# A change to a kernel

A Trainium2 kernel in raw Bass. Each change is traced through the code before it is run; then its result is given, and at the end why.

## The inputs

From the reference program:

~~~python
D_MODEL = 1024
BATCH = 1
SEQ = 512
DEPTH = 2
N_MIXERS = 2
N_HEADS = 16
HEAD_DIM = D_MODEL // N_HEADS
ATTN_WIDTH = N_HEADS * HEAD_DIM
Q_BLOCK = 128
CONV_WIDTH = D_MODEL
CONV_TAPS = 3
PLE_DIM = 256
N_ATTN_LAYERS = (DEPTH + 1) // 2
N_CONV_LAYERS = DEPTH // 2
ATTN_IN_COLS = 4 * ATTN_WIDTH + N_HEADS
CONV_IN_COLS = 4 * CONV_WIDTH
RMS_EPS = 1e-6
kernel_name = "fox_shortconv_interleaved_hybrid"
_drawn_inputs = setup_inputs
def setup_inputs(seed: int = 0) -> dict:
    key = jax.random.key(seed)
    ks = jax.random.split(key, 16)
    f32 = jnp.float32
    d = D_MODEL
    x = jax.random.normal(ks[0], (BATCH, SEQ, d), f32)
    p = jax.random.normal(ks[1], (DEPTH, BATCH, SEQ, PLE_DIM), f32)
    attn_w_in = jax.random.normal(ks[2], (N_ATTN_LAYERS, d, ATTN_IN_COLS), f32) * d ** -0.5
    attn_b_f = jax.random.uniform(ks[3], (N_ATTN_LAYERS, N_HEADS), f32, 1.0, 4.0)
    attn_w_out = jax.random.normal(ks[4], (N_ATTN_LAYERS, ATTN_WIDTH, d), f32) * ATTN_WIDTH ** -0.5
    conv_w_in = jax.random.normal(ks[5], (N_CONV_LAYERS, d, CONV_IN_COLS), f32) * d ** -0.5
    conv_kernel = jax.random.normal(ks[6], (N_CONV_LAYERS, CONV_TAPS, CONV_WIDTH), f32) * CONV_TAPS ** -0.5
    conv_w_out = jax.random.normal(ks[7], (N_CONV_LAYERS, CONV_WIDTH, d), f32) * CONV_WIDTH ** -0.5
    norm_pre = 1.0 + 0.05 * jax.random.normal(ks[8], (DEPTH, d), f32)
    norm_post = 1.0 + 0.05 * jax.random.normal(ks[9], (DEPTH, d), f32)
    pe_norm = 1.0 + 0.05 * jax.random.normal(ks[10], (DEPTH, d), f32)
    pe_w_gate = jax.random.normal(ks[11], (DEPTH, d, d), f32) * d ** -0.5
    pe_w_proj = jax.random.normal(ks[12], (DEPTH, PLE_DIM, d), f32) * PLE_DIM ** -0.5
    return {"x": x, "p": p,
            "attn_w_in": attn_w_in, "attn_b_f": attn_b_f, "attn_w_out": attn_w_out,
            "conv_w_in": conv_w_in, "conv_kernel": conv_kernel, "conv_w_out": conv_w_out,
            "norm_pre": norm_pre, "norm_post": norm_post,
            "pe_norm": pe_norm, "pe_w_gate": pe_w_gate, "pe_w_proj": pe_w_proj}
def setup_inputs(seed=0):
    import zlib
    import numpy as np
    out = dict(_drawn_inputs(seed))
    spreads = {}
    factors = {'pe_norm': 5.23}
    for name, (base, spread) in spreads.items():
        noise = np.random.default_rng([zlib.crc32(name.encode()), seed]).standard_normal(out[name].shape)
        drawn = base * np.exp(spread * noise) if base else spread * noise
        out[name] = __import__('jax').numpy.asarray(drawn.astype(out[name].dtype))
    for name, factor in factors.items():
        out[name] = (out[name] * factor).astype(out[name].dtype)
    return out
~~~

## The kernel

This version passes the check below. Parts that the changes do not touch are left out, as marked.

~~~python
from contextlib import ExitStack
import numpy as np
import concourse.bass as bass
from concourse import mybir
F32 = mybir.dt.float32
F32R = mybir.dt.float32r
ALU = mybir.AluOpType
ACT = mybir.ActivationFunctionType
P = 128
SEQ = 512
D = 1024
KT = D // P
TT = SEQ // P
HEADS = 16
DH = D // HEADS
PAIRS = HEADS // 2
PLE = 256
PLE_KT = PLE // P
TAPS = 3
EPS = 1e-6
MASKED = -1e30
RING = 4
RAW = 2
LOGIT_BUFS = 4
PT_STEP = (TT - 1) * P
PLE_STEPS = KT // 2
WIDE = 2
STEP_QKVZ = 0
TAIL_STEPS = 2 * (KT - 1) + PLE_STEPS
STEP_OUT = [STEP_QKVZ + 4 * PAIRS, STEP_QKVZ + 4 * PAIRS + TAIL_STEPS + 4 * KT]
STEP_PLE = [s + KT - 1 for s in STEP_OUT]
STEP_GATE = [s + PLE_STEPS for s in STEP_PLE]
STEP_CONV = STEP_OUT[0] + TAIL_STEPS
SLOT_QKVZ = 0
SLOT_OUT = [SLOT_QKVZ + 4 * PAIRS, SLOT_QKVZ + 4 * PAIRS + 6 * KT]
SLOT_GATE = [s + KT for s in SLOT_OUT]
SLOT_CONV = SLOT_GATE[0] + KT
SLOTS = SLOT_GATE[1] + KT
PLE_AFTER = [6, 8]
F_PART = 32
TR_BANKS = 3
SUM_IN_PSUM = 3
USE_V = 0
USE_T = -8
ACT_H = [0, 3 * KT]
ACT_U = [KT, 4 * KT]
ACT_G = [2 * KT, 5 * KT]
SCORE_AT = {0: 0, 1: 1, 2: 2, 3: 3, 6: 4, 7: 5, 8: 6, 9: 7}
TRANSPOSE_AT = {3: 0, 4: 1, 5: 2, 6: 3, 9: 4, 10: 5, 11: 6, 12: 7}
PV_AT = {8: 0, 13: 1}
SUM_AT = {9: 0, 14: 1}
WEIGHTS_AT = 2
V_AT = 14
GROUPS = 16
PLE_COPY_AT = {1: [0], 2: [1], 3: [3]}
PLE_COPY_BEHIND = {2: [2]}
P_AT = 4
NORM_AFTER = KT - 3
SQUARES_AT = {0: [0], 2: [1], 4: [2], 6: [3]}
SUMS_AT = {4: [1], 6: [2], 7: [3, 4, 5, 6, 7]}
SQUARE_BANKS = 4
TURN_0_WEIGHTS = {5: [0], 8: [1], 14: [2, 3]}
WARM = 11
LO_TILES = 2
def wait(eng, sem, count):
    if not isinstance(count, int) or count > 0:
        eng.wait_ge(sem, count)
def stream(slot):
    return slot + sum(slot > s + after for s in SLOT_OUT for after in PLE_AFTER)
def ple_stream(l, k):
    return stream(SLOT_OUT[l] + PLE_AFTER[k]) + 1
def tile_step(first, m):
    return first + m - (m > WIDE)
def trunk(nc, xT_in, pT_in, weights, f_in, b_f_in, pre_in, post_in, pe_in, taps_in, outT):
    negc_dram = nc.dram_tensor("negc_scratch", [HEADS, SEQ], F32).ap()
    ctx = ExitStack()
    with ctx:
        def sb(name, shape, dt=F32, at=ctx):
            return at.enter_context(nc.sbuf_tensor(name, shape, dt))
        def sem(name):
            return ctx.enter_context(nc.semaphore(name))
        xT = sb("xT", [P, KT, SEQ])
        act_hi = [sb(f"act{i}_hi", [P, KT, SEQ], F32R) for i in range(2)]
        act_lo = [sb(f"act{i}_lo", [P, KT, SEQ], F32R) for i in range(2)]
        w_raw = [sb(f"w_raw{i}", [P, KT, P]) for i in range(RAW)]
        w_hi = [sb(f"w_hi{i}", [P, KT, P], F32R) for i in range(RING)]
        w_lo = [sb(f"w_lo{i}", [P, KT, P], F32R) for i in range(RING)]
        ident = sb("ident", [P, P])
# ... lines 89 to 154 left out
        ps_pj = [ctx.enter_context(nc.psum_tensor(f"ps_pj{i}", [P, SEQ], F32)) for i in range(2)]
        ps_sc = [ctx.enter_context(nc.psum_tensor(f"ps_sc{i}", [P, SEQ], F32)) for i in range(2)]
        ps_tr = [ctx.enter_context(nc.psum_tensor(f"ps_tr{i}", [P, SEQ], F32)) for i in range(TR_BANKS)]
        ps_o = ctx.enter_context(nc.psum_tensor("ps_o", [P, SEQ], F32))
# ... lines 159 to 169 left out
        pj_done = sem("pj_done")
# ... lines 171 to 191 left out
        q_hi_done = sem("q_hi_done")
        q_lo_done = sem("q_lo_done")
        k_hi_done = sem("k_hi_done")
        qk_ready = sem("qk_ready")
        v_hi_done = sem("v_hi_done")
        z_tanh_done = sem("z_tanh_done")
# ... lines 198 to 219 left out
        g_scaled = sem("g_scaled")
        x_new = sem("x_new")
        v_self = sem("v_self")
        g_tanh = sem("g_tanh")
# ... lines 224 to 228 left out
        def count(c, per, m0, jj):
            return c + per * m0 + 2 * per * jj
        def halved(c, per, m0, jj):
            return (c + per * m0) // 2 + per * jj
        def tr_uses(c, m0, jj):
            return c // TR_BANKS + 9 // TR_BANKS * (m0 + 2 * jj)
        def last_step(slot):
            for l in range(2):
                for first_slot, first in ((SLOT_OUT[l], STEP_OUT[l]), (SLOT_GATE[l], STEP_GATE[l])):
                    m = slot - first_slot
                    if 0 <= m < KT:
                        return tile_step(first, m - (m == WIDE))
            return slot + (TAIL_STEPS - 2 * KT) * (slot >= SLOT_CONV)
        def parts(l, m):
            n = 2 if l == 1 and m == KT - 1 else 1
            return [slice(i * SEQ // n, (i + 1) * SEQ // n) for i in range(n)]
        def causal(pt, i):
            part = pt[:, i * P:i * P + PT_STEP * (i + 1)]
            return part.rearrange("p (k c) -> p k c", c=PT_STEP)[:, :, 0:P]
        @block.sync
        def _(sp):
            def load_slot(slot, place):
                wait(sp, w_ready, slot - RAW + 1)
                src = weights[bass.ds(slot, 1), :, :].rearrange("o p (k c) -> p (o k) c", c=P)
                sp.dma_start(w_raw[place % RAW][:], src).then_inc(w_loaded[place % RAW], 16)
            def load_bias(a, h):
                wait(sp, logit_ready, 8 * a - 8 + 4 * h + 4)
                for i in range(TT):
                    n = (i + 1) * P
                    row = negc_dram[bass.ds(2 * a + h, 1), 0:n]
                    sp.dma_start(bias[h][:, i, 0:n], row.to_broadcast([P, n])).then_inc(bias_loaded[h], 16)
            for k in range(KT):
                sp.dma_start(xT[:, k, :], xT_in[k]).then_inc(x_loaded[k], 16)
                if k == 0:
                    sp.dma_start(g_pre[:], pre_in).then_inc(g_loaded[0], 16)
                    sp.dma_start(f_raw[:], f_in).then_inc(f_loaded, 16)
                    load_slot(0, 0)
            load_slot(1, 1)
            sp.dma_start(b_f[:], b_f_in).then_inc(g_loaded[1], 16)
            load_slot(2, 2)
            load_slot(3, 3)
            sp.wait_ge(f_chain, 1)
            sp.dma_start(negc_dram, f_negc[:]).then_inc(negc_stored, 16)
            sp.wait_ge(negc_stored, 16)
            load_bias(0, 1)
            load_slot(4, 4)
            load_slot(5, 5)
            load_slot(6, 6)
            sp.dma_start(g_post[:], post_in).then_inc(g_loaded[2], 16)
            sp.dma_start(g_pe[:], pe_in).then_inc(g_loaded[3], 16)
            sp.dma_start(taps[:], taps_in).then_inc(g_loaded[4], 16)
            for slot in range(7, 10):
                load_slot(slot, slot)
            def turn(m):
                load_bias(m, 0)
                load_slot(6 + 4 * m, 6)
                load_slot(7 + 4 * m, 7)
                load_bias(m, 1)
                load_slot(8 + 4 * m, 8)
                load_slot(9 + 4 * m, 9)
            with sp.Fori(1, PAIRS) as m:
                turn(m)
            after = stream(SLOT_CONV) + RAW
            for slot in range(6 + 4 * PAIRS, after):
                load_slot(slot, slot)
                if slot == 7 + 4 * PAIRS:
                    sp.wait_ge(act_ready, ACT_U[0] + KT)
                    sp.dma_start(p_in[:], pT_in[0]).then_inc(p_loaded, 16)
            with sp.Fori(0, KT) as m:
                for j in range(4):
                    load_slot(4 * m + after + j, after + j)
            sp.wait_ge(p_ready, 1)
            sp.dma_start(p_in[:], pT_in[1]).then_inc(p_loaded, 16)
            for slot in range(after + 4 * KT, stream(SLOTS)):
                load_slot(slot, slot)
            for m in range(KT):
                for i, tokens in enumerate(parts(1, m)):
                    sp.wait_ge(x_new, 3 * KT + m + i + 1)
                    sp.dma_start(outT[m, :, tokens], xT[:, m, tokens]).then_inc(stored, 16)
            sp.wait_ge(stored, 16 * (KT + 1))
# ... lines 309 to 321 left out
            def weight_lo(slot, place):
                pool.wait_ge(w_hi_done, slot + stream(place) - place + 1)
                if place in [slot + 4 for slot in SLOT_GATE]:
                    pool.wait_ge(w_ready, stream(place))
                for k in range(0, KT, LO_TILES):
                    tiles = slice(k, k + LO_TILES)
                    last = nc.gpsimd.tensor_tensor(w_lo[place % RING][:, tiles], w_raw[stream(place) % RAW][:, tiles],
                                                   w_hi[place % RING][:, tiles], ALU.subtract)
                last.then_inc(w_ready, 1)
            def mask_rows(a, h):
                pool.wait_ge(bias_loaded[h], 64 * a + 64 * h)
                for i in range(TT):
                    diagonal = bias[h][:, i, i * P:(i + 1) * P]
                    nc.gpsimd.tensor_tensor(diagonal, diagonal, future, ALU.add).then_inc(bias_ready[h], 1)
            def turn(m):
                weight_lo(3 + 4 * m, 3)
                weight_lo(4 + 4 * m, 4)
                mask_rows(m, 0)
                weight_lo(5 + 4 * m, 5)
                weight_lo(6 + 4 * m, 6)
                mask_rows(m, 1)
# ... lines 343 to 355 left out
            def add_square(n):
                if n % KT > 0:
                    pool.wait_ge(sq_ready, n - n // KT)
                    pool.wait_ge(acc_done, n)
                    nc.gpsimd.tensor_tensor(acc[:], acc[:], sq[n % 2][:], ALU.add).then_inc(acc_done, 1)
# ... lines 361 to 372 left out
        def _(act):
            def weight_hi(slot, place):
                position = stream(place)
                act.wait_ge(w_loaded[position % RAW], 16 * (position // RAW + 1) + (16 // RAW) * (slot - place))
                if place >= RING:
                    act.wait_ge(pj_done, last_step(place - RING) + 1 + (slot - place))
                nc.scalar.copy(w_hi[place % RING][:], w_raw[position % RAW][:]).then_inc(w_hi_done, 1)
            def ple_weight_hi(l, k):
                position = ple_stream(l, k)
                act.wait_ge(w_loaded[position % RAW], 16 * (position // RAW + 1))
                nc.scalar.copy(w_ple_hi[:, k], w_raw[position % RAW][:].rearrange("p k c -> p (k c)")
                               ).then_inc(w_hi_done, 1)
            def log_exp_tables():
                nc.scalar.preload_act_table_set("natural_log_exp_and_others")
            def x_square(n):
                out = x_acc if n == 0 else ps_square[(n - 1) % SQUARE_BANKS]
                wait(act, x_sum, n - SQUARE_BANKS)
                nc.scalar.activation(out[:], xT[:, n, :], ACT.Square).then_inc(x_sq_act, 1)
            log_exp_tables()
            act.wait_ge(g_loaded[0], 16)
            for k in range(KT):
                act.wait_ge(x_loaded[k], 16)
                nc.scalar.activation(act_hi[0][:, k, :], xT[:, k, :], ACT.Copy, scale=g_pre[:, 0, k:k + 1]
                                     ).then_inc(act_hi_done, 1)
                if k == 0:
                    act.wait_ge(f_loaded, 16)
                    nc.scalar.copy(f_w[:, :, 0:F_PART], f_raw[:]).then_inc(f_hi_done, 1)
                for n in SQUARES_AT.get(k, []):
                    x_square(n)
            act.wait_ge(w_hi_done, 1)
            weight_hi(1, 1)
            for n in range(4, KT):
                x_square(n)
            def norm_scale(n, out, power=-0.5):
                act.wait_ge(ms_done, n + 1)
                nc.scalar.activation(ln_ms[:], ps_o[:], ACT.Ln, bias=EPS).then_inc(ln_done, 1)
                act.wait_ge(ln_done, n + 1)
                nc.scalar.activation(out, ln_ms[:], ACT.Exp, scale=power).then_inc(rs_ready, 1)
            def acc_round(n):
                act.wait_ge(acc_done, KT * n)
                nc.scalar.copy(acc_hi[:], acc[:]).then_inc(acc_hi_done, 1)
            def norm_keep():
                nc.scalar.activation(rs[:], ln_ms[:], ACT.Exp, scale=-0.5).then_inc(rs_kept, 1)
            act.wait_ge(f_done, 1)
            nc.scalar.copy(f_half[:], ps_sc[0][F_PART:F_PART + HEADS, :]).then_inc(f_half_done, 1)
            norm_scale(0, rs[:])
            weight_hi(2, 2)
            act.wait_ge(g_loaded[1], 16)
            act.wait_ge(f_scaled, 1)
            nc.scalar.activation(f_abs[:], f_x[1][:], ACT.Abs, bias=b_f[:]).then_inc(f_act, 1)
            act.wait_ge(f_act, 1)
            nc.scalar.activation(f_ln[:], f_abs[:], ACT.Exp, scale=-1.0).then_inc(f_act, 1)
            act.wait_ge(f_act, 2)
            nc.scalar.activation(f_ln[:], f_ln[:], ACT.Ln, bias=1.0).then_inc(f_act, 1)
            nc.scalar.preload_act_table(ACT.Tanh)
            def score_exp(u, m0, jj):
                act.wait_ge(logit_ready, count(u + 1 - 8, 8, m0, jj))
                b, n = u % LOGIT_BUFS, (u % TT + 1) * P
                nc.scalar.activation(logit[b][:, 0:n], logit[b][:, 0:n], ACT.Exp, scale=-1.0, bias=nmax[:, b:b + 1],
                                     accum_out=rsum[:, b:b + 1]).then_inc(exp_done, 1)
            def pt_round(u, m0, jj):
                n = USE_T + 9 * m0 + u
                act.wait_ge(tr_done, count(USE_T + u + 1, 9, m0, jj))
                if u % TT == 0:
                    wait(act, pv_done, count(u // TT - 2, 2, m0, jj))
                i = u % TT
                nc.scalar.copy(causal(pt_hi, i), ps_tr[n % TR_BANKS][:, 0:(i + 1) * P].rearrange("p (k c) -> p k c", c=P)
                               ).then_inc(pt_hi_done, 1)
            def head_half(h, m0, jj):
                act.wait_ge(pv_done, count(h - 1, 2, m0, jj))
                wait(act, o_free, count(h + 1 - 4, 2, m0, jj))
                own, other = slice(h * DH, h * DH + DH), slice(DH - h * DH, 2 * DH - h * DH)
                nc.scalar.copy(o_half[own, :], ps_o[other, :]).then_inc(o_half_done, 1)
            def turn(m0, jj, project, attend):
                m = m0 + 2 * jj
                b = m0 % 2
                s = STEP_QKVZ + 4 * m0
                for g in range(GROUPS):
                    if attend and g in TRANSPOSE_AT:
                        pt_round(TRANSPOSE_AT[g], m0, jj)
                    if attend and g in SCORE_AT:
                        score_exp(SCORE_AT[g], m0, jj)
                    if g == 1 and attend:
                        act.wait_ge(pj_free[(s - 1) % 2], halved(STEP_QKVZ - 1, 4, m0, jj) + 1)
                        nc.scalar.activation(z_tanh[:], scaled[1][:], ACT.Tanh, scale=0.5
                                             ).then_inc(z_tanh_done, 1)
                    if g in (4, 5) and project:
                        h = g - 4
                        act.wait_ge(pj_free[s % 2], halved(STEP_QKVZ, 4, m0, jj) + 1)
                        for r in range(2):
                            last = nc.scalar.copy(q_hi[b][h][r * DH:r * DH + DH, :], scaled[0][h * DH:h * DH + DH, :])
                        last.then_inc(q_hi_done, 1)
                    if g == 8 and project:
                        act.wait_ge(pj_free[(s + 1) % 2], halved(STEP_QKVZ + 1, 4, m0, jj) + 1)
                        for h in range(2):
                            own = slice(h * DH, h * DH + DH)
                            last = nc.scalar.copy(k_st[b][h][own, :], scaled[1][own, :])
                        last.then_inc(k_hi_done, 1)
                    if g == WEIGHTS_AT and not project:
                        weight_hi(SLOT_OUT[0] + 3, SLOT_OUT[0] + 3)
                    if g % 4 == WEIGHTS_AT and project and attend:
                        weight_hi(count(3 + g // 4, 4, m0, jj), 3 + 4 * m0 + g // 4)
                    if attend and g in SUM_AT:
                        head_half(SUM_AT[g], m0, jj)
                    if g == V_AT and project:
                        n = USE_V
                        act.wait_ge(tr_done, count(USE_V + 1, 9, m0, jj))
# ... lines 480 to 484 left out
                        last.then_inc(v_hi_done, 1)
                    if not attend:
                        for j in TURN_0_WEIGHTS.get(g, []):
                            weight_hi(3 + j, 3 + j)
                    if attend and g == GROUPS - 1:
                        act.wait_ge(u_ready, m)
                        nc.scalar.copy(act_hi[1][:, bass.ds(m - 1, 1), :], o_u[:].rearrange("p (o c) -> p o c", o=1)
# ... lines 492 to 500 left out
            def square(n, src):
                if n == 2 * KT:
                    act.wait_ge(g_scaled, WIDE + 1)
                    nc.scalar.activation(ps_wide[:], src, ACT.Square).then_inc(acc_done, 1)
                elif n % KT == 0:
                    act.wait_ge(ms_done, n // KT + 1)
                    nc.scalar.activation(acc[:], src, ACT.Square).then_inc(acc_done, 1)
                else:
                    wait(act, acc_done, n - 1)
                    nc.scalar.activation(sq[n % 2][:], src, ACT.Square).then_inc(sq_ready, 1)
            for l in range(2):
                a_g, a_h = act_hi[l], act_hi[1 - l]
                log_exp_tables()
                if l == 1:
                    weight_hi(SLOT_OUT[l] + 3, SLOT_OUT[l] + 3)
                for m in range(KT):
                    s = tile_step(STEP_OUT[l], m)
                    if m == WIDE:
                        act.wait_ge(wide_done, 2 * l + 1)
                        bank = ps_wide
# ... lines 521 to 524 left out
                    if m == 0:
                        act.wait_ge(g_loaded[2], 16)
                    last = nc.scalar.activation(yT[:, m, :], bank[:], ACT.Copy, scale=g_post[:, l, m:m + 1])
                    if m != WIDE:
                        last.then_inc(pj_free[s % 2], 1)
                    if m < KT - 1:
                        weight_hi(SLOT_OUT[l] + m + 4, SLOT_OUT[l] + m + 4)
                    if m + 4 in PLE_AFTER:
                        ple_weight_hi(l, PLE_AFTER.index(m + 4))
                    if m == P_AT:
                        act.wait_ge(p_loaded, 16 * l + 16)
                        nc.scalar.copy(p_hi[:], p_in[:]).then_inc(p_hi_done, 1)
                weight_hi(SLOT_GATE[l] + 3, SLOT_GATE[l] + 3)
                norm_scale(3 * l + 1, ps_o[:])
                act.wait_ge(g_loaded[3], 16)
                def ple_copy(m):
                    s = STEP_PLE[l] + m
                    act.wait_ge(pj_done, s + 1)
                    nc.scalar.copy(pleT[:, m, :], ps_pj[s % 2][:]).then_inc(pj_free[s % 2], 1)
                for m in range(KT):
                    act.wait_ge(x_new, 2 * KT * l + m + 1)
                    nc.scalar.activation(a_g[:, m, :], xT[:, m, :], ACT.Copy, scale=g_pe[:, l, m:m + 1]
                                         ).then_inc(act_hi_done, 1)
                    for tile in PLE_COPY_AT.get(m, []):
                        ple_copy(tile)
                    square(3 * KT * l + KT + m, xT[:, m, :])
                    for tile in PLE_COPY_BEHIND.get(m, []):
                        ple_copy(tile)
                acc_round(3 * l + 2)
                def gate_copy(m):
                    wait(act, g_scaled, (WIDE + 1) * l)
                    s = STEP_GATE[l] + m
                    act.wait_ge(pj_done, s + 1)
                    nc.scalar.copy(g_raw[m][:], ps_pj[s % 2][:]).then_inc(pj_free[s % 2], 1)
                def gate_weight(m):
                    if m < KT + 3 * (l == 0):
                        weight_hi(SLOT_GATE[l] + m, SLOT_GATE[l] + m)
                gate_copy(0)
                gate_copy(1)
# ... lines 564 to 566 left out
                def gate_next(m):
                    if l == 0 and m >= 0:
                        act.wait_ge(x_new, KT + m + 1)
                        nc.scalar.activation(a_h[:, m, :], xT[:, m, :], ACT.Copy, scale=g_pre[:, 1, m:m + 1]
                                             ).then_inc(act_hi_done, 1)
                        square(2 * KT + m, xT[:, m, :])
                for m in range(KT):
# ... lines 574 to 576 left out
                    for i, tokens in enumerate(parts(l, m)):
                        if m <= WIDE:
                            act.wait_ge(g_scaled, (WIDE + 1) * l + m + 1)
                        else:
                            s = tile_step(STEP_GATE[l], m) + i
                            act.wait_ge(pj_free[s % 2], s // 2 + 1)
                        nc.scalar.activation(t_b[m % 2][:, tokens], t_a[m % 2][:, tokens], ACT.Tanh, scale=0.5
                                             ).then_inc(g_tanh, 1)
                    gate_next(m - 1)
# ... lines 586 to 590 left out
                if l == 0:
# ... lines 592 to 595 left out
                    with act.Fori(0, KT) as m:
                        for j in range(4):
                            slot = SLOT_CONV + 3 + j
                            weight_hi(4 * m + slot, slot)
                        sz = STEP_CONV + 3
                        act.wait_ge(pj_free[sz % 2], sz // 2 + 1 + 2 * m)
                        nc.scalar.activation(cv_t[:], cv_z[:], ACT.Tanh, scale=0.5).then_inc(cz_tanh, 1)
                        act.wait_ge(cv_self, 6 * m + 6)
                        nc.scalar.copy(act_hi[0][:, bass.ds(m, 1), :], cv_z[:].rearrange("p (o c) -> p o c", o=1)
                                       ).then_inc(act_hi_done, 1)
        @block.vector
        def _(dve):
            for k in range(KT):
                dve.wait_ge(act_hi_done, k + 1)
                nc.vector.scalar_tensor_tensor(act_lo[0][:, k, :], xT[:, k, :], g_pre[:, 0, k:k + 1],
                                               act_hi[0][:, k, :], ALU.mult, ALU.subtract
                                               ).then_inc(act_ready, 1)
                if k == 0:
                    dve.wait_ge(w_loaded[0], 16)
                    nc.vector.tensor_copy(w_hi[0][:], w_raw[0][:]).then_inc(w_hi_done, 1)
                for n in SUMS_AT.get(k, []):
                    dve.wait_ge(x_sq_act, n + 1)
                    wait(dve, x_sum, n - 1)
                    nc.vector.tensor_tensor(x_acc[:], ps_square[(n - 1) % SQUARE_BANKS][:], x_acc[:], ALU.add
                                            ).then_inc(x_sum, 1)
            dve.wait_ge(f_half_done, 1)
            nc.vector.tensor_tensor(f_x[0][:], ps_sc[0][0:HEADS, :], f_half[:], ALU.add).then_inc(f_sum, 1)
            dve.wait_ge(rs_ready, 1)
            dve.wait_ge(f_sum, 1)
            nc.vector.tensor_tensor(f_x[1][:], f_x[0][:], rs[0:HEADS, :], ALU.mult).then_inc(f_scaled, 1)
            dve.wait_ge(g_loaded[1], 16)
            dve.wait_ge(f_scaled, 1)
            nc.vector.tensor_scalar(f_min[:], f_x[1][:], b_f[:], 0.0, ALU.add, ALU.min).then_inc(f_floor, 1)
            def forget_sums():
                dve.wait_ge(f_floor, 1)
                dve.wait_ge(f_act, 3)
                nc.vector.tensor_tensor_scan(f_negc[:], f_ln[:], f_min[:], 0.0, ALU.add, ALU.subtract
                                             ).then_inc(f_chain, 1)
            def first_bias():
                dve.wait_ge(consts, 5)
                dve.wait_ge(negc_wide, 1)
                for i in range(TT):
                    n = (i + 1) * P
                    nc.vector.scalar_tensor_tensor(bias[0][:, i, 0:n], ps_negc[:, 0:n], float(D), mask[:, SEQ - n:SEQ],
                                                   ALU.mult, ALU.add).then_inc(bias_ready[0], 1)
            def score_logits(u, m0, jj):
                h, i, b, n = u // TT, u % TT, u % LOGIT_BUFS, (u % TT + 1) * P
                dve.wait_ge(sc_done, count(u + 1 - 8, 8, m0, jj))
                if i == 0:
                    dve.wait_ge(bias_ready[h], count(0, 4, m0, jj))
                if u >= LOGIT_BUFS:
                    dve.wait_ge(tr_done, count(USE_T + u - 4 + 1, 9, m0, jj))
                else:
                    wait(dve, tr_done, count(USE_T - 9 + u + 4 + 1, 9, m0, jj))
                nc.vector.memset(gap[:, b:b + 1], 0.0)
                nc.vector.tensor_tensor_reduce(out=logit[b][:, 0:n], in0=ps_sc[u % 2][:, 0:n], in1=bias[h][:, i, 0:n],
                                               scale=-1.0, scalar=3e38, op0=ALU.add, op1=ALU.min,
                                               accum_out=nmax[:, b:b + 1]).then_inc(logit_ready, 1)
            def normalise(u, m0, jj):
                b, n = u % LOGIT_BUFS, (u % TT + 1) * P
                dve.wait_ge(exp_done, count(u + 1 - 8, 8, m0, jj))
                nc.vector.reciprocal(rrec[:, b:b + 1], rsum[:, b:b + 1]).then_inc(rec_done, 1)
                dve.wait_ge(rec_done, count(u + 1 - 8, 8, m0, jj))
                nc.vector.tensor_scalar(logit[b][:, 0:n], logit[b][:, 0:n], rrec[:, b:b + 1], None, ALU.mult
                                        ).then_inc(prob_ready, 1)
            def pt_rest(u, m0, jj):
                n, i = USE_T + 9 * m0 + u, u % TT
                dve.wait_ge(pt_hi_done, count(u + 1 - 8, 8, m0, jj))
                nc.vector.tensor_tensor(causal(pt_lo, i), ps_tr[n % TR_BANKS][:, 0:(i + 1) * P].rearrange("p (k c) -> p k c", c=P),
                                        causal(pt_hi, i), ALU.subtract).then_inc(tr_free[n % TR_BANKS], 1)
            def head_sum(h, m0, jj):
                dve.wait_ge(o_half_done, count(h - 1, 2, m0, jj))
                own = slice(h * DH, h * DH + DH)
                nc.vector.tensor_tensor(o_u[own, :], ps_o[own, :], o_half[own, :], ALU.add).then_inc(o_free, 1)
            def turn(m0, jj, project, attend):
                m = m0 + 2 * jj
                b = m0 % 2
                s = STEP_QKVZ + 4 * m0
                def scale(j):
                    bank = (s + j) % 2
                    dve.wait_ge(pj_done, count(STEP_QKVZ + j + 1, 4, m0, jj))
                    nc.vector.scalar_tensor_tensor(scaled[j % 2][:], ps_pj[bank][:], DH ** -0.5 if j == 0 else 1.0,
                                                   rs[:], ALU.mult, ALU.mult).then_inc(pj_free[bank], 1)
                for g in range(GROUPS):
                    if g == 0 and attend:
                        scale(-1)
                    if g == 4 and project:
                        scale(0)
                    if g == 4 and not attend:
                        scale(1)
                        forget_sums()
                    if g == 11 and not attend:
                        first_bias()
                    if g == 8 and project and attend:
                        scale(1)
                    if g == 12 and project:
                        dve.wait_ge(q_lo_done, m + 1)
                        scale(2)
                    if attend and g in SCORE_AT:
                        score_logits(SCORE_AT[g], m0, jj)
                    if attend and g - 1 in SCORE_AT:
                        normalise(SCORE_AT[g - 1], m0, jj)
                    if attend and g in TRANSPOSE_AT:
                        pt_rest(TRANSPOSE_AT[g], m0, jj)
                    if g == 2 and attend:
                        dve.wait_ge(z_tanh_done, m)
                        nc.vector.scalar_tensor_tensor(z_silu[:], z_tanh[:], 1.0, scaled[1][:], ALU.add, ALU.mult)
                    if g in (5, 6) and project:
                        h = g - 5
                        dve.wait_ge(q_hi_done, count(h + 1, 2, m0, jj))
                        for r in range(2):
                            part = slice(h * DH, h * DH + DH)
                            last = nc.vector.tensor_tensor(q_lo[b][h][r * DH:r * DH + DH, :], scaled[0][part, :],
                                                           q_hi[b][h][part, :], ALU.subtract)
                        if h == 1:
                            last.then_inc(q_lo_done, 1)
                    if g in (9, 10) and project:
                        h = g - 9
                        dve.wait_ge(k_hi_done, m + 1)
                        own, other = slice(h * DH, h * DH + DH), slice(DH - h * DH, 2 * DH - h * DH)
                        last = nc.vector.tensor_tensor(k_st[b][h][other, :], scaled[1][own, :],
                                                       k_st[b][h][own, :], ALU.subtract)
                        if h == 1:
                            last.then_inc(qk_ready, 1)
                    if attend and g - 1 in SUM_AT:
                        head_sum(SUM_AT[g - 1], m0, jj)
                    if attend and g == GROUPS - 1:
                        dve.wait_ge(o_free, count(0, 2, m0, jj))
                        nc.vector.scalar_tensor_tensor(o_u[:], o_u[:], 0.5, z_silu[:], ALU.mult, ALU.mult
                                                       ).then_inc(u_ready, 1)
                    if g == GROUPS - 1 and project:
                        n = USE_V
                        dve.wait_ge(v_hi_done, m + 1)
# ... lines 729 to 733 left out
                        last.then_inc(tr_free[n % TR_BANKS], 1)
                    if attend and g == GROUPS - 1:
                        dve.wait_ge(act_hi_done, m + KT)
                        tile = bass.ds(m - 1, 1)
# ... lines 738 to 746 left out
            def add_square(n):
                if n % KT > 0:
                    dve.wait_ge(sq_ready, n - n // KT)
                    dve.wait_ge(acc_done, n)
                    total = ps_wide if n // KT + 1 == SUM_IN_PSUM else acc
                    out = acc if n % KT == KT - 1 else total
                    nc.vector.tensor_tensor(out[:], total[:], sq[n % 2][:], ALU.add).then_inc(acc_done, 1)
            def chain(ins):
                ins.then_inc(v_self, 1)
                chained[0] += 1
                return chained[0]
            def acc_rest(n):
                dve.wait_ge(acc_hi_done, n)
                nc.vector.tensor_tensor(acc_lo[:], acc[:], acc_hi[:], ALU.subtract).then_inc(acc_lo_done, 1)
            for l in range(2):
                a_g, a_h = (act_hi[l], act_lo[l]), (act_hi[1 - l], act_lo[1 - l])
                def weight_lo(position, lo, hi):
                    dve.wait_ge(w_hi_done, position + 1)
                    dve.wait_ge(w_ready, position)
                    raw = w_raw[position % RAW][:].rearrange("p k c -> p (k c)")
                    nc.vector.tensor_tensor(lo, raw, hi, ALU.subtract).then_inc(w_ready, 1)
                def slot_lo(slot):
                    lo, hi = (w[slot % RING][:].rearrange("p k c -> p (k c)") for w in (w_lo, w_hi))
                    weight_lo(stream(slot), lo, hi)
# ... lines 771 to 785 left out
                for m in range(-1, KT + 1):
                    if 0 <= m < KT:
                        dve.wait_ge(v_self, links[m])
                        nc.vector.tensor_tensor(xT[:, m, :], xT[:, m, :], t_a[m % 2][:], ALU.add).then_inc(x_new, 1)
                    if m > 0:
                        dve.wait_ge(act_hi_done, ACT_G[l] + m)
# ... lines 792 to 799 left out
                def gate_rest(m):
                    if l == 0 and m >= 0:
                        dve.wait_ge(act_hi_done, ACT_H[1] + m + 1)
                        nc.vector.scalar_tensor_tensor(a_h[1][:, m, :], xT[:, m, :], g_pre[:, 1, m:m + 1],
                                                       a_h[0][:, m, :], ALU.mult, ALU.subtract
                                                       ).then_inc(act_ready, 1)
                        add_square(2 * KT + m)
                def gate_scale(m, i=0):
                    if m < WIDE:
                        s = STEP_GATE[l] + m
                        dve.wait_ge(pj_free[s % 2], s // 2 + 1)
                        nc.vector.tensor_tensor(t_a[m][:], g_raw[m][:], ps_o[:], ALU.mult).then_inc(g_scaled, 1)
                    elif m == WIDE:
                        dve.wait_ge(rs_kept, 2 * l + 1)
                        dve.wait_ge(wide_done, 2 * l + 2)
                        nc.vector.tensor_tensor(t_a[m % 2][:], ps_wide[:], rs[:], ALU.mult).then_inc(g_scaled, 1)
                    else:
                        s = tile_step(STEP_GATE[l], m) + i
                        tokens = parts(l, m)[i]
                        dve.wait_ge(pj_done, s + 1)
                        nc.vector.tensor_tensor(t_a[m % 2][:, tokens], ps_pj[s % 2][:, tokens], rs[:, tokens],
                                                ALU.mult).then_inc(pj_free[s % 2], 1)
                gate_scale(0)
                for m in range(KT):
                    whole = len(parts(l, m)) == 1
                    if m == 0:
                        gate_scale(1)
                    elif m > 1 and whole:
                        gate_scale(m)
                    gate_rest(m - 2)
                    ple = pleT[:, m, :] if m < PLE_STEPS else ps_ple[m - PLE_STEPS][:]
                    gated = t_a[m % 2] if m < PLE_STEPS else ps_ple[m - PLE_STEPS]
                    for i, tokens in enumerate(parts(l, m)):
                        if not whole:
                            gate_scale(m, i)
                        dve.wait_ge(g_tanh, KT * l + m + i + 1)
                        link = chain(nc.vector.scalar_tensor_tensor(gated[:, tokens], t_b[m % 2][:, tokens], 1.0,
                                                                    ple[:, tokens], ALU.add, ALU.mult))
                        dve.wait_ge(v_self, link)
                        nc.vector.scalar_tensor_tensor(xT[:, m, tokens], gated[:, tokens], 0.5, xT[:, m, tokens],
                                                       ALU.mult, ALU.add).then_inc(x_new, 1)
                gate_rest(KT - 2)
                gate_rest(KT - 1)
                if l == 1:
                    continue
                acc_rest(2)
                nc.vector.memset(cv_w[:, 0:TAPS - 1], 0.0).then_inc(cv_pad, 1)
                dve.wait_ge(rs_ready, 4)
                dve.wait_ge(cv_pad, 1)
                dve.wait_ge(g_loaded[4], 16)
                with dve.Fori(0, KT) as m:
                    s = [STEP_CONV + j for j in range(4)]
                    bank = [ps_pj[i % 2] for i in s]
                    dve.wait_ge(pj_done, 4 * m + s[0] + 1)
# ... lines 854 to 887 left out
        def _(pe):
            def products(bank, place, a, ks, first, last, w=None, tokens=slice(0, SEQ)):
                for k in ks:
                    w_h = w_hi[place % RING][:, k, :] if w is None else w[k][0]
                    w_l = w_lo[place % RING][:, k, :] if w is None else w[k][1]
                    out = bank[:, tokens]
                    nc.tensor.matmul(out, w_h, a[0][:, k, tokens], start=k == first, stop=False)
                    nc.tensor.matmul(out, w_h, a[1][:, k, tokens], start=False, stop=False)
                    end = nc.tensor.matmul(out, w_l, a[0][:, k, tokens], start=False, stop=k == last)
                return end
            act0, act1 = (act_hi[0], act_lo[0]), (act_hi[1], act_lo[1])
            def transposes(n, tiles):
                for t, tile in enumerate(tiles):
                    last = nc.tensor.transpose(ps_tr[n % TR_BANKS][:, t * P:(t + 1) * P], tile, ident[:])
                last.then_inc(tr_done, 1)
            def norm_mean(n):
                pe.wait_ge(acc_done, KT * n)
                nc.tensor.matmul(ps_o[:], mean_f[:], acc[:], start=True, stop=True).then_inc(ms_done, 1)
            def split_mean(n):
                pe.wait_ge(mean_rounded, 1)
                pe.wait_ge(acc_lo_done, n)
                nc.tensor.matmul(ps_o[:], mean_r[:], acc_hi[:], start=True, stop=False)
                nc.tensor.matmul(ps_o[:], mean_r[:], acc_lo[:], start=False, stop=True).then_inc(ms_done, 1)
            def first_hi(j, ks):
                pe.wait_ge(w_hi_done, SLOT_QKVZ + j + 1)
                for k in ks:
                    w = w_hi[(SLOT_QKVZ + j) % RING][:, k, :]
                    bank = ps_pj[(STEP_QKVZ + j) % 2]
                    nc.tensor.matmul(bank[:], w, act_hi[0][:, k, :], start=k == 0, stop=False)
                    nc.tensor.matmul(bank[:], w, act_lo[0][:, k, :], start=False, stop=False)
            def first_lo(j):
                pe.wait_ge(w_ready, SLOT_QKVZ + j + 1)
                for k in range(KT):
                    end = nc.tensor.matmul(ps_pj[(STEP_QKVZ + j) % 2][:], w_lo[(SLOT_QKVZ + j) % RING][:, k, :],
                                           act_hi[0][:, k, :], start=False, stop=k == KT - 1)
                end.then_inc(pj_done, 1)
            pe.wait_ge(consts, 3)
            for _ in range(WARM):
                nc.tensor.matmul(ps_pj[1][:, 0:P], mean_f[:], mean_f[:], start=True, stop=True)
            pe.wait_ge(f_ready, 1)
            for k in range(KT):
                pe.wait_ge(act_ready, k + 1)
                nc.tensor.matmul(ps_sc[0][0:2 * F_PART, :], f_w[:, k, :], act_hi[0][:, k, :], start=k == 0, stop=False)
                end = nc.tensor.matmul(ps_sc[0][0:2 * F_PART, :], f_w[:, k, :], act_lo[0][:, k, :], start=False,
                                       stop=k == KT - 1)
                if k == KT - 1:
                    end.then_inc(f_done, 1)
                first_hi(0, [k])
            first_hi(1, range(KT))
            pe.wait_ge(x_sum, KT - 1)
            nc.tensor.matmul(ps_o[:], mean_f[:], x_acc[:], start=True, stop=True).then_inc(ms_done, 1)
            first_lo(0)
            first_lo(1)
            pe.wait_ge(pj_free[0], 1)
            first_hi(2, range(KT))
            pe.wait_ge(f_chain, 1)
            nc.tensor.matmul(ps_negc[:], mean_f[0:1, :], f_negc[0:1, :], start=True, stop=True).then_inc(negc_wide, 1)
            first_lo(2)
            pe.wait_ge(pj_free[1], 1)
            first_hi(3, range(KT))
            pe.wait_ge(pj_free[0], 2)
            transposes(USE_V, [scaled[0][:, t * P:(t + 1) * P] for t in range(TT)])
            first_lo(3)
            def turn(m0, jj, project, attend):
                b = m0 % 2
                for g in range(GROUPS):
                    j = g // 4
                    s = STEP_QKVZ + 4 * m0 + j
                    if attend and g in TRANSPOSE_AT:
                        u = TRANSPOSE_AT[g]
                        pe.wait_ge(prob_ready, count(u + 1 - 8, 8, m0, jj))
                        wait(pe, tr_free[(USE_T + u) % TR_BANKS], tr_uses(USE_T + u, m0, jj))
                        transposes(USE_T + u, [logit[u % LOGIT_BUFS][:, k * P:(k + 1) * P] for k in range(u % TT + 1)])
                    if g == V_AT and project:
                        sv = STEP_QKVZ + 4 * m0 + 2
                        pe.wait_ge(pj_free[sv % 2], halved(STEP_QKVZ + 2, 4, m0, jj) + 1)
                        wait(pe, tr_free[USE_V % TR_BANKS], tr_uses(USE_V, m0, jj))
                        transposes(USE_V, [scaled[0][:, t * P:(t + 1) * P] for t in range(TT)])
                    if attend and g in SCORE_AT:
                        u = SCORE_AT[g]
                        h, i = u // TT, u % TT
                        if g == 0:
                            pe.wait_ge(qk_ready, count(0, 1, m0, jj))
                        if m0 == 1 and g == 0:
                            pe.wait_ge(f_sum, 1)
# ... lines 973 to 976 left out
                        nc.tensor.matmul(ps_sc[u % 2][:, keys], q_lo[1 - b][h][:, queries], k_st[1 - b][h][:, keys],
                                         start=False, stop=True).then_inc(sc_done, 1)
                    if project:
                        if g % 4 == 0:
                            pe.wait_ge(w_ready, count(SLOT_QKVZ + j + 1, 4, m0, jj))
# ... lines 982 to 984 left out
                        if g % 4 == 3:
                            end.then_inc(pj_done, 1)
                    elif not project and g < 2 * (KT - 1):
                        j, k = g // (KT - 1), g % (KT - 1)
                        s = STEP_OUT[0] + j
# ... lines 990 to 994 left out
                        products(ps_pj[s % 2], SLOT_OUT[0] + j, act1, [k], 0, KT - 1)
                    if attend and g in PV_AT:
                        h = PV_AT[g]
                        n = USE_T + 4 * h + 3
# ... lines 999 to 1012 left out
            def weights_ready(slot, more=0):
                pe.wait_ge(w_ready, stream(slot) + 1 + more)
            def step(s, slot, a, tiles, tokens_in_turn=(slice(0, SEQ),), between={}):
                weights_ready(slot)
                for i, tokens in enumerate(tokens_in_turn):
                    bank = (s + i) % 2
                    pe.wait_ge(pj_free[bank], (s + i) // 2)
                    for k in range(KT):
                        if k in between:
                            between[k]()
                        pe.wait_ge(act_ready, tiles + k + 1)
                        end = products(ps_pj[bank], slot, a, [k], 0, KT - 1, tokens=tokens)
                    end.then_inc(pj_done, 1)
            def side_by_side(s, slot, a, tiles, wide=False, between={}, from_k=0, lead=False):
                def part(k, j):
                    pe.wait_ge(act_ready, tiles + k + 1)
                    if j == 1 and k in between:
                        between[k]()
                    if k == 0:
                        weights_ready(slot + j)
                        pe.wait_ge(pj_free[(s + j) % 2], (s + j) // 2)
                    end = products(ps_pj[(s + j) % 2], slot + j, a, [k], 0, KT - 1)
                    if k == KT - 1:
                        end.then_inc(pj_done, 1)
                if lead:
                    part(from_k, 0)
                for k in range(from_k, KT):
                    if not lead:
                        part(k, 0)
                    elif k < KT - 1:
                        part(k + 1, 0)
                    part(k, 1)
                    if wide:
                        if k == 0:
                            weights_ready(slot + WIDE)
                        end = products(ps_wide, slot + WIDE, a, [k], 0, KT - 1)
                        if k == KT - 1:
                            end.then_inc(wide_done, 1)
            for l in range(2):
                a_u, a_g = (act1, act0) if l == 0 else (act0, act1)
                if l == 0:
                    weights_ready(SLOT_OUT[l] + WIDE)
                    products(ps_wide, SLOT_OUT[l] + WIDE, a_u, range(KT - 1), 0, KT - 1)
                side_by_side(STEP_OUT[l], SLOT_OUT[l], a_u, ACT_U[l], True, from_k=(KT - 1) * (1 - l), lead=l == 1)
                for m in range(WIDE + 1, KT):
                    step(tile_step(STEP_OUT[l], m), SLOT_OUT[l] + m, a_u, ACT_U[l])
                pe.wait_ge(p_ready, l + 1)
                pe.wait_ge(w_ready, ple_stream(l, PLE_KT - 1) + 1)
                def ple_tile(bank, m):
                    w = [(w_ple_hi[:, k, m * P:(m + 1) * P], w_ple_lo[:, k, m * P:(m + 1) * P])
                         for k in range(PLE_KT)]
                    for k in range(PLE_KT):
                        if m == NORM_AFTER and k == 1:
                            norm_mean(3 * l + 1)
                        end = products(bank, 0, (p_hi, p_lo), [k], 0, PLE_KT - 1, w)
                    return end
# ... lines 1069 to 1075 left out
                split_mean(2 * l + 1)
                for m in range(WIDE + 1, KT):
                    step(tile_step(STEP_GATE[l], m), SLOT_GATE[l] + m, a_g, ACT_G[l], parts(l, m))
                if l == 0:
                    side_by_side(STEP_CONV, SLOT_CONV, act1, ACT_H[1],
                                 between={KT - 3: lambda: split_mean(2)}, lead=True)
                    def conv_steps(m, js):
                        for j in js:
                            s, slot = STEP_CONV + j, SLOT_CONV + j
                            weights_ready(slot, 4 * m)
                            pe.wait_ge(pj_free[s % 2], 2 * m + s // 2)
                            end = products(ps_pj[s % 2], slot, act1, range(KT), 0, KT - 1)
                            end.then_inc(pj_done, 1)
# ... lines 1089 to 1091 left out
def slots(w):
    n = w.shape[1] // P
    return w.reshape(KT, P, n, P).transpose(2, 1, 0, 3).reshape(n, P, D)
def weight_stream(attn_w_in, attn_w_out, conv_w_in, conv_w_out, pe_w_gate, pe_w_proj):
    qkvz = slots(attn_w_in[0][:, :4 * D]).reshape(4, PAIRS, P, D).transpose(1, 0, 2, 3).reshape(4 * PAIRS, P, D)
    bchz = slots(conv_w_in[0]).reshape(4, KT, P, D)
    chbz = bchz[[1, 2, 0, 3]].transpose(1, 0, 2, 3).reshape(4 * KT, P, D)
    tails = []
    for i, w in enumerate((attn_w_out, conv_w_out)):
        tail = list(slots(w[0])) + list(slots(pe_w_gate[i]))
        for k in reversed(range(PLE_KT)):
            tail.insert(PLE_AFTER[k] + 1, pe_w_proj[i][k * P:(k + 1) * P])
        tails.append(np.stack(tail))
    return np.concatenate([qkvz, tails[0], chbz, tails[1]])
def kernel(**inputs):
# ... lines 1107 to 1125 left out
    args = [nc.dram_tensor(name, v.shape, mybir.dt.from_np(v.dtype), kind="ExternalInput").ap()
            for name, v in arrays.items()]
    out = nc.dram_tensor("out_0", (KT, P, SEQ), F32, kind="ExternalOutput").ap()
# ... lines 1129 to 1132 left out
~~~

## The check

Each version is built for the chip and then run in the instruction-level simulator with its race detector on. The run must end, and the outputs must be finite and agree with the reference within bounds. A version can fail by a data race, a semaphore race, a deadlock, NaN or inf, wrong values, a read of memory that it has not written, or a refusal by the build. The simulator fills memory that was never written with NaN and refuses most reads of bytes that still belong to an earlier tile. The race detector takes semaphore waits and drains, with what follows from them, as order. Queue order serves between TensorE's matmuls and transposes, except in the row-tile case below; on another engine it does not order a compute instruction's write after an earlier compute instruction's read, whatever the distance. It also counts as data races, when nothing orders them, two engines on one PSUM bank and 32-partition quadrant, reads included; two matmuls from different row tiles of one tiling mode into one bank and quadrant; and two Pool instructions in which different Q7 cores both read or both write the same 16 partitions, the cores being counted from each operand's start partition. A wait on an engine's compute instruction covers its earlier compute instructions. Most reads of SBUF or PSUM bytes last written under another tensor's name are refused, padding included.

## Change 1, to the kernel above

~~~diff
--- before.py
+++ after.py
@@ -59,7 +59,7 @@
 SQUARES_AT = {0: [0], 2: [1], 4: [2], 6: [3]}
 SUMS_AT = {4: [1], 6: [2], 7: [3, 4, 5, 6, 7]}
 SQUARE_BANKS = 4
-TURN_0_WEIGHTS = {5: [0], 8: [1], 14: [2, 3]}
+TURN_0_WEIGHTS = {8: [1], 14: [2, 3]}
 WARM = 11
 LO_TILES = 2
 def wait(eng, sem, count):
@@ -269,10 +269,10 @@
             load_slot(3, 3)
             sp.wait_ge(f_chain, 1)
             sp.dma_start(negc_dram, f_negc[:]).then_inc(negc_stored, 16)
+            load_slot(4, 4)
+            load_slot(5, 5)
             sp.wait_ge(negc_stored, 16)
             load_bias(0, 1)
-            load_slot(4, 4)
-            load_slot(5, 5)
             load_slot(6, 6)
             sp.dma_start(g_post[:], post_in).then_inc(g_loaded[2], 16)
             sp.dma_start(g_pe[:], pe_in).then_inc(g_loaded[3], 16)
@@ -424,6 +424,7 @@
             nc.scalar.activation(f_ln[:], f_abs[:], ACT.Exp, scale=-1.0).then_inc(f_act, 1)
             act.wait_ge(f_act, 2)
             nc.scalar.activation(f_ln[:], f_ln[:], ACT.Ln, bias=1.0).then_inc(f_act, 1)
+            weight_hi(3, 3)
             nc.scalar.preload_act_table(ACT.Tanh)
             def score_exp(u, m0, jj):
                 act.wait_ge(logit_ready, count(u + 1 - 8, 8, m0, jj))
@@ -684,11 +685,14 @@
                     if g == 4 and not attend:
                         scale(1)
                         forget_sums()
+                    if g == 7 and not attend:
+                        dve.wait_ge(q_lo_done, 1)
+                        scale(2)
                     if g == 11 and not attend:
                         first_bias()
                     if g == 8 and project and attend:
                         scale(1)
-                    if g == 12 and project:
+                    if g == 12 and project and attend:
                         dve.wait_ge(q_lo_done, m + 1)
                         scale(2)
                     if attend and g in SCORE_AT:
~~~

### Trace

1. Hunks in order.
   - `TURN_0_WEIGHTS` loses `5: [0]`, which was `weight_hi(3, 3)` in ScalarE's turn 0.
   - SP issues `load_slot(4, 4)` and `load_slot(5, 5)` before `wait_ge(negc_stored, 16)` and `load_bias(0, 1)`. Touched: w_raw[0], w_raw[1], w_loaded, bias[1].
   - ScalarE gains `weight_hi(3, 3)` between the forget Ln and the Tanh preload. Touched: w_hi[3], w_hi_done.
   - VectorE's turn 0 runs `scale(2)` at g 7 instead of g 12. Touched: scaled[0], ps_pj[0], pj_free[0].
   - The g 12 copy is limited to `project and attend`.

2. Is slot 3 rounded exactly once and in order? stream(3)=3, so it waits w_loaded[1] >= 32, which slots 1 and 3 supply. 3 < RING, so there is no pj_done wait. `load_slot(3, 3)` needs w_ready >= 2 and precedes SP's f_chain wait. w_hi_done runs 1 (VectorE), 2, 3, 4, then 5 at g 8 and 6, 7 at g 14. The sequence is unchanged. The copy follows the Ln that raises f_act to 3, so it cannot block f_chain.

3. Can the raw loads overwrite live bytes? Slot 4 goes into w_raw[0] after w_ready >= 3. That is slot 2's subtraction, whose `wait_ge(w_hi_done, slot + ...)` covers its rounding. Slot 5 goes into w_raw[1] after w_ready >= 4, behind slot 3's subtraction. Both readers are covered.

4. Can SP now hang? w_ready 4 needs w_hi_done 4, now raised in ScalarE's prologue, and Pool's `weight_lo(3, 3)`. A cycle would need Pool to wait on bias_loaded[1] >= 64 before slot 3. The printed `turn` puts mask_rows(m, 1) after four weight_lo calls; Pool's code for turn 0 is left out. No printed line makes a cycle.

5. Does the bias still read stored data? `negc_stored` still stands directly before `load_bias(0, 1)`, whose logit_ready count is -4 and skipped. DRAM order holds. The loads put ahead use other buffers.

6. Does early scale(2) destroy Q in scaled[0]? Its readers are ScalarE at g 4 and 5 and VectorE at g 5 and 6. VectorE's g 5 and 6 wait q_hi_done 1 and 2, and `wait_ge(q_lo_done, 1)` follows the h = 1 increment. Both engines' reads are ordered before the write. K sits in scaled[1] and is untouched for g 8 to 10.

7. Can scale(2) block for ever at g 7? It waits pj_done >= 3, from `first_lo(2)`. That PE chain needs pj_free[0] >= 1 (scale(0) at g 4), f_chain >= 1 (forget_sums at g 4) and w_ready >= 3. All precede g 7. No later VectorE step is needed.

8. pj_free[0] is 1 after scale(0) and 2 after scale(2), in VectorE order as before. ScalarE's g 4 and 5 waits of >= 1 stay safe because the overwrite needs q_lo_done. Turn 1's scale(0) waits pj_done 5, after the V transposes in PE order, so scaled[0] is not reused early.

9. What did the old position also order? scale(2) used to follow `first_bias` (g 11), so `pe.wait_ge(pj_free[0], 2)` also covered the read of ps_negc. Now the V transposes into ps_tr[0] may run while first_bias still reads ps_negc. The eight full banks are ps_pj 2, ps_sc 2, ps_tr 3 and ps_o, so ps_negc must share one; its declaration is left out.
   - ps_tr[0] would race with the V transposes.
   - ps_sc would race with turn 1's scores, which wait qk_ready (g 10) and f_sum, unless an omitted line waits more.
   - ps_tr[1] and ps_tr[2] are next used after prob_ready, and ps_o after that; both follow first_bias and are safe.

   The explicit `f_sum` wait guards the forget logits' ps_sc[0], and no comparable bias_ready wait is printed. That hints at another bank for ps_negc. The point stays open.

10. V path: transposes reach tr_done 1 earlier, ScalarE waits for it at g 14, and VectorE's v_hi_done wait at g 15 follows. ps_tr[0]'s next use waits tr_free. ps_pj[0] is rewritten only after pj_free[0] reaches 2. Later turns keep g 12, and the last turn had `project` false already.

11. Weighing: semaphore counts, raw buffers and Q's reuse all close on printed lines. The riskiest access is first_bias's read of ps_negc against the earlier V transposes; it is harmless if the shared bank is ps_tr[1], ps_tr[2] or ps_o. No printed line shows a fault, so a pass is forecast, with a bank race as the main alternative.

Verdict before the run: it passes the check (chance of passing: 69 in 100).

### Result

The version failed with a data race.

~~~text
RaceCondition: Single-core race (core 0)
WRITE(scaled1) without proper synchronization with prior op READ(scaled1) which is DVE instruction #28, but this WRITE is only synchronized with DVE instructions through #27.
Prior Instruction I-1482 : DVE TensorTensor wait:S[k_hi_done]>=1 out=[dt.float32r@k_st00_set+32768:[[512, 64], [1, 512]]] in=[dt.float32@scaled1_set:[[512, 64], [1, 512]], dt.float32r@k_st00_set:[[512, 64], [1, 512]]] op=AluOpType.subtract 
Current Instruction I-1495 : DVE TensorScalarPtr wait:S[pj_done]>=4 out=[dt.float32@scaled1_set:[[512, 128], [1, 512]]] in=[dt.float32@ps_pj1_set:[[512, 128], [1, 512]], 1, dt.float32@rs_set:[[512, 128], [1, 512]]] op0=AluOpType.mult reverse0=False op1=AluOpType.mult reverse1=False apply_transpose=False is_tensor_scalar_addr=False is_scalar_tensor_tensor=True is_tensor_tensor_scan=False negate_second_output=False  update:S[pj_free1]++1
~~~

## Trying a fix

The message names VectorE's turn 1 `scale(-1)`, waiting `pj_done` >= 4, which rewrites `scaled1` while the h = 0 K subtraction of turn 0 (g 9), instruction #28, may still read it. `pj_done` 4 comes from `first_lo(3)`, behind PE's `pe.wait_ge(pj_free[0], 2)`. That count is `scale(2)`: at g 12 it covered g 9 and 10, but the added `if g == 7 and not attend:` block raises it before them. The write must wait for both subtractions; `qk_ready`, raised at h = 1, covers them and leaves g 7 in place. The same lost cover reaches `first_bias` at g 11: turn 1's scores wait only for g 10. If `ps_negc` shares `ps_sc[1]`, likely possible from left-out lines, PE also needs `bias_ready[0]` >= 4.

~~~diff
--- before.py
+++ after.py
@@ -680,4 +680,5 @@
                 for g in range(GROUPS):
                     if g == 0 and attend:
+                        dve.wait_ge(qk_ready, m)
                         scale(-1)
                     if g == 4 and project:
@@ -975,4 +976,5 @@
                         if m0 == 1 and g == 0:
                             pe.wait_ge(f_sum, 1)
+                            pe.wait_ge(bias_ready[0], 4)
                         wait(pe, logit_ready, count(u - 8 - 1, 8, m0, jj))
                         queries, keys = slice(i * P, (i + 1) * P), slice(0, (i + 1) * P)
~~~

In turn m, `qk_ready` reaches m through the preceding turn's g 10, so both reads of `scaled[1]` finish before `scale(-1)`. PE's wait closes on `first_bias`, which needs only `negc_wide` and constants, and Pool's further increments follow the four counted ones. Neither wait forms a cycle. The remaining risk is a left-out alias, such as `ps_negc` in `ps_tr[0]`, although the V transposes and `first_bias` both precede the reported write. Chance of passing: 85 in 100.

The patched version passed the check.

The run confirms that `dve.wait_ge(qk_ready, m)` cures the reported race; the patched version was not run on a chip. In turns after turn 1 it repeats order that `scale(2)` at g 12 of the preceding turn gives. On a chip, by the model named below, it only states an order that already holds. `pe.wait_ge(bias_ready[0], 4)` rests on a guess about left-out lines, was not tested alone and, as far as the lines shown tell, keeps turn 1's first two scores from overlapping `first_bias`. No run shows that it is needed. "turn 1's scores wait only for g 10" is too wide. It fits u = 0 and 1, since `f_sum` is raised before g 10 on VectorE. The `logit_ready` wait in the patch's context has the count u - 1 in turn 1, so from u = 2 on the scores follow `first_bias`. The rest of lines 973 to 976 is left out.

## Why change 1 failed

The check's rule decides the case: on VectorE, queue order does not order a write after an earlier read. A wait on an engine's compute instruction covers its earlier compute instructions, so before the change the late `scale(2)` carried the K reads along, although the h = 0 read has no increment of its own.

On a chip only the checker objects, by the Trainium skill's model of held Vector instructions. The h = 1 subtraction's first SBUF input starts at partition 64, #28's at 0, so it starts only once #28 has finished, long before the write.

The trace in hindsight. Step 6 is true but too narrow: "K sits in scaled[1] and is untouched for g 8 to 10." It checked only the buffer that scale(2) overwrites. Step 9 asked the right question, "What did the old position also order?", but followed only ps_negc. It did not list the other VectorE work between g 7 and g 12. The printed waits between the K reads and the write are k_hi_done, consts, negc_wide and v_hi_done, and v_hi_done also descends from pj_free[0] = 2, so none reaches past scale(2). Step 11's "No printed line shows a fault" is therefore false: the reads, the write and the waits that make this race are printed.

Step 5 misstates a count: for `load_bias(0, 1)`, 8·0 − 8 + 4 + 4 is 0, not −4. The wait is still skipped.

Step 9's possible bank conflict is not shown by any run. The patched version keeps scale(2) at g 7 and does not order `first_bias` against the V transposes, yet it passes, so the simulator finds no race between them. For ps_sc the run settles nothing, since the added PE wait would cover that case.

To carry over. When an instruction with an increment moves earlier in an engine's queue, list every instruction it jumps over: their reads and writes lose the cover of that increment. For each buffer read find the next write, and for each buffer written the next read or write, in PSUM also another engine's next access, reads included, to the same bank and 32-partition quadrant, and see what still orders it.
